# A change to a kernel

A Trainium2 kernel in raw Bass. Each change is traced through the code before it is run; then its result is given, and at the end why.

## The inputs

From the reference program:

~~~python
D_MODEL = 1024
BATCH = 1
SEQ = 2048
DEPTH = 2
N_META = 16
BLOCK = 128
ROPE_THETA = 10000.0
NORM_EPS = 1e-6
NEG_INF = -1e30
A_HEADS = 16
A_KV_HEADS = 2
A_HEAD_DIM = D_MODEL // A_HEADS
A_GROUP = A_HEADS // A_KV_HEADS
A_WINDOW = 128
A_Q_W = A_HEADS * A_HEAD_DIM
A_KV_W = A_KV_HEADS * A_HEAD_DIM
A_QKV = A_Q_W + 2 * A_KV_W
B_HEADS = 16
B_NOPE = 64
B_ROPE = 32
B_V = 64
B_Q_RANK = D_MODEL // 4
B_KV_RANK = D_MODEL // 8
B_IN = B_Q_RANK + B_KV_RANK + B_ROPE
N_GROUPS = 4
EXPERTS_PER_GROUP = 8
N_EXPERTS = N_GROUPS * EXPERTS_PER_GROUP
TOP_K = 2
D_EXPERT = D_MODEL // 4
MOE_BLOCK = 128
N_A_LAYERS = (DEPTH + 1) // 2
N_B_LAYERS = DEPTH // 2
kernel_name = "hybrid_swa_sink_mla_hier_moe_meta"
_drawn_inputs = setup_inputs
def setup_inputs(seed: int = 0) -> dict:
    key = jax.random.key(seed)
    ks = iter(jax.random.split(key, 32))
    f32 = jnp.float32
    def nrm(shape):
        return jax.random.normal(next(ks), shape, f32)
    def dense(shape, fan_in):
        return nrm(shape) * (fan_in ** -0.5)
    def gain(shape):
        return 1.0 + 0.02 * nrm(shape)
    return {
        "x": nrm((BATCH, SEQ, D_MODEL)),
        "meta_tokens": nrm((N_META, D_MODEL)),
        "attn_norm": gain((DEPTH, D_MODEL)),
        "ffn_norm": gain((DEPTH, D_MODEL)),
        "final_norm": gain((D_MODEL,)),
        "a_w_qkv": dense((N_A_LAYERS, D_MODEL, A_QKV), D_MODEL),
        "a_b_qkv": 0.02 * nrm((N_A_LAYERS, A_QKV)),
        "a_sinks": 0.5 * nrm((N_A_LAYERS, A_HEADS)),
        "a_w_o": dense((N_A_LAYERS, A_Q_W, D_MODEL), A_Q_W),
        "a_b_o": 0.02 * nrm((N_A_LAYERS, D_MODEL)),
        "b_w_in": dense((N_B_LAYERS, D_MODEL, B_IN), D_MODEL),
        "b_q_norm": gain((N_B_LAYERS, B_Q_RANK)),
        "b_kv_norm": gain((N_B_LAYERS, B_KV_RANK)),
        "b_w_uq": dense((N_B_LAYERS, B_Q_RANK, B_HEADS * (B_NOPE + B_ROPE)), B_Q_RANK),
        "b_w_ukv": dense((N_B_LAYERS, B_KV_RANK, B_HEADS * (B_NOPE + B_V)), B_KV_RANK),
        "b_w_o": dense((N_B_LAYERS, B_HEADS * B_V, D_MODEL), B_HEADS * B_V),
        "moe_w_group": dense((DEPTH, D_MODEL, N_GROUPS), D_MODEL),
        "moe_b_group": 0.01 * nrm((DEPTH, N_GROUPS)),
        "moe_w_router": dense((DEPTH, D_MODEL, N_EXPERTS), D_MODEL),
        "moe_b_router": 0.01 * nrm((DEPTH, N_EXPERTS)),
        "moe_w_gate": dense((DEPTH, N_EXPERTS, D_MODEL, D_EXPERT), D_MODEL),
        "moe_w_up": dense((DEPTH, N_EXPERTS, D_MODEL, D_EXPERT), D_MODEL),
        "moe_w_down": dense((DEPTH, N_EXPERTS, D_EXPERT, D_MODEL), D_EXPERT),
    }
def setup_inputs(seed=0):
    import zlib
    import numpy as np
    out = dict(_drawn_inputs(seed))
    spreads = {}
    factors = {'final_norm': 2.877,
     'a_sinks': 6.854,
     'b_q_norm': 5.696,
     'b_kv_norm': 6.176,
     'moe_b_group': 3.599}
    for name, (base, spread) in spreads.items():
        noise = np.random.default_rng([zlib.crc32(name.encode()), seed]).standard_normal(out[name].shape)
        drawn = base * np.exp(spread * noise) if base else spread * noise
        out[name] = __import__('jax').numpy.asarray(drawn.astype(out[name].dtype))
    for name, factor in factors.items():
        out[name] = (out[name] * factor).astype(out[name].dtype)
    return out
~~~

## The kernel

This version passes the check below. Parts that the changes do not touch are left out, as marked.

~~~python
import math
from contextlib import ExitStack
import concourse.bass as bass
import numpy as np
from concourse import mybir
F32 = mybir.dt.float32
F32R = mybir.dt.float32r
BF16 = mybir.dt.bfloat16
I32 = mybir.dt.int32
U32 = mybir.dt.uint32
ALU = mybir.AluOpType
ACT = mybir.ActivationFunctionType
AX = mybir.AxisListType
P = 128
D = 1024
DC = D // P
SEQ = 2048
META = 16
NT = 1 + SEQ // P
ROWS = NT * P
# ... lines 21 to 32 left out
GROUPS, PER, EXPERTS = 4, 8, 32
FE = D // 4
FC = FE // P
CAP = 160
OVER = -(-(KEYS - CAP) // P)
STRIDE = CAP + OVER * P
SLOTS = EXPERTS * STRIDE + 2 * P
TC = [(0, P), (P, CAP - P)]
EARLY = 10
BEYOND = 2 * KEYS // P
assert CAP > P and BEYOND == EXPERTS
class At:
    def __init__(self, turn, c, unroll=2):
        self.turn, self.c, self.unroll = turn, c, unroll
    def back(self, k):
        return At(self.turn, self.c - k, self.unroll)
# ... lines 49 to 51 left out
    def live(self, total=NT):
        return self.turn is not None or 0 <= self.c < total
    def after(self, k):
        return self.turn is not None or self.c >= k
# ... lines 56 to 67 left out
    def count(self, per, more):
        return self.n * per + more
def over_steps(eng, first, last, loop_from, loop_to, body, unroll=2):
# ... lines 71 to 89 left out
    def sem(self, name):
        self.taken.append(self.nc.alloc_semaphore(f"{self.tag}_{name}"))
        return self.taken[-1]
# ... lines 93 to 100 left out
def bcast(vec, n):
    return vec.rearrange("(a n) -> a n", a=1).to_broadcast([P, n])
def attention_a(nc, io, dram):
    with ExitStack() as ctx:
# ... lines 105 to 112 left out
        ident = s.sb("ident", [P, P])
# ... lines 114 to 142 left out
        oT = s.sb("oT", [P, 2, DC * P])
# ... lines 144 to 147 left out
        S = s.ps("S", [P, 2, 2, 512])
        PT = s.ps("PT", [P, 2, 512])
        O = s.ps("O", [P, 512])
        consts, early = s.sem("consts"), s.sem("early")
        zeroed = s.sem("zeroed")
# ... lines 153 to 159 left out
        flipped_x = s.sem("flipped_x")
# ... lines 161 to 168 left out
        scored = s.sem("scored")
# ... lines 170 to 181 left out
        NCONST = 3
        def live(n):
            return 0 <= n < NT
# ... lines 185 to 188 left out
        with nc.Block() as block:
            @block.sync
            def _(sp):
# ... lines 192 to 215 left out
                sp.dma_start(bqkv[:, :], bcast(io["a_b_qkv"][0, :], QKV)).then_inc(consts, 16)
                sp.dma_start(sinks[:, :], bcast(io["a_sinks"][0, :], HEADS)).then_inc(consts, 16)
                sp.dma_start(mask[:, :, :], io["mask_a"].rearrange("(t p) k -> p t k", p=P)).then_inc(consts, 16)
# ... lines 219 to 233 left out
                for b in range(2):
                    sp.wait_ge(o_out[b], 16 * ((NT + 1 - b) // 2))
            @block.gpsimd
            def _(pool):
# ... lines 238 to 242 left out
                pool.drain().then_inc(zeroed, 1)
                pool.wait_ge(consts, 16 * NCONST)
# ... lines 245 to 299 left out
            def _(act):
                def high(n, b):
                    act.wait_ge(flipped_x, 2 * n + 1 + b)
                    if n >= 1:
                        act.wait_ge(projected, 3 * n)
                    nc.scalar.copy(x_hi[:, 4 * b:4 * b + 4, :].rearrange("p c t -> p (c t)"), PRJ[:, :]).then_inc(x_high, 1)
                def square(n):
                    act.wait_ge(x_in[n % 2], 16 * (n // 2 + 1))
                    if n == 0:
                        act.wait_ge(zeroed, 1)
# ... lines 310 to 313 left out
                def raise_q(n, b):
                    act.wait_ge(flipped_qk, 3 * n + 1 + b)
                    if n >= 2:
                        act.wait_ge(scored, PAIRS * (n - 1))
                    nc.scalar.copy(q_hi[:, n % 2, 4 * b:4 * b + 4, :].rearrange("p c t -> p (c t)"), PRJ[:, :]).then_inc(qk_high, 1)
                def raise_k(n):
                    act.wait_ge(flipped_qk, 3 * n + 3)
                    if n == 0:
                        act.wait_ge(zeroed, 1)
                        for r in range(4):
                            nc.scalar.copy(k_hi[:, r, 0:META], PRJ[:, 0:META])
                    if n >= 3:
                        act.wait_ge(scored, PAIRS * (n - 2))
                    nc.scalar.copy(k_hi[:, (n + 1) % 4, META:META + P], PRJ[:, 0:P])
                    nc.scalar.copy(k_hi[:, n % 4, META + P:BAND], PRJ[:, 0:P]).then_inc(qk_high, 1)
# ... lines 329 to 336 left out
                act.wait_ge(early, 32)
# ... lines 338 to 347 left out
                for q in range(NP + 6):
# ... lines 349 to 367 left out
                    if 0 <= u < NP:
                        H, i = divmod(u, 4)
                        if i % 2:
# ... lines 371 to 373 left out
                            nc.scalar.copy(pT[:, u % 3, :], PT[:, 1, :]).then_inc(copied_act, 1)
# ... lines 375 to 377 left out
            def _(dve):
# ... lines 379 to 425 left out
                def keep_o(H):
# ... lines 427 to 430 left out
                    nc.vector.tensor_copy(oT[:, n % 2, 512 * b:512 * b + 512], O[:, :]).then_inc(o_ready, 1)
                dve.wait_ge(early, 32)
# ... lines 433 to 438 left out
                dve.wait_ge(consts, 16 * NCONST)
# ... lines 440 to 447 left out
                for q in range(NP + 8):
# ... lines 449 to 451 left out
                    if q < NP:
                        H, i = divmod(q, 4)
                        dve.wait_ge(scored, q + 1)
# ... lines 455 to 482 left out
            def _(pe):
                pe.wait_ge(early, 32)
                def flip_x(n, b):
# ... lines 486 to 489 left out
                    if b == 0:
                        pe.wait_ge(x_in[n % 2], 16 * (n // 2 + 1))
                        if n == 0:
                            pe.wait_ge(zeroed, 1)
                    for c in range(4):
                        last = nc.tensor.transpose(PRJ[:, P * c:P * c + P], x[:, n % 2, 512 * b + P * c:512 * b + P * c + P], ident[:, :])
                    last.then_inc(flipped_x, 1)
# ... lines 497 to 520 left out
                def flip_k(n):
                    pe.wait_ge(roped, 2 * n + 2)
                    pe.wait_ge(qk_low, 3 * n + 2)
                    nc.tensor.transpose(PRJ[:, 0:P], qr[:, QW:], ident[:, :]).then_inc(flipped_qk, 1)
# ... lines 525 to 536 left out
                for q in range(NP + 7):
                    n, k = divmod(q, PAIRS)
                    if q < NP:
                        if k == 0:
                            pe.wait_ge(qk_low, 3 * n + 3)
                            if n == 0:
                                pe.wait_ge(zeroed, 1)
# ... lines 544 to 549 left out
                        last.then_inc(scored, 1)
                    job(n, k)
                    u = q - 6
                    if 0 <= u < NP:
# ... lines 554 to 563 left out
                        if i == 3:
                            pe.wait_ge(scaled, 3 * H + 3)
                            pe.wait_ge(copied_dve, 3 * H + 2)
                            nc.tensor.transpose(PT[:, 0, 0:P], pmeta[:, H % 2, :], ident[:, :]).then_inc(flipped, 1)
# ... lines 568 to 592 left out
def project_and_route(nc, io, dram, keep, layer):
    with ExitStack() as ctx:
        s = Space(nc, ctx, f"pr{layer}")
        first = layer == 0
        NL = GROUPS + EXPERTS
        skip = 0 if first else 1
        T = NT - skip
        loop_to = T - 1 - (T - 1 - 4) % 2
        def part(t):
            return t[P * skip:t.shape[0], :]
        wo = s.sb("wo", [P, 4, D])
        wo_hi, wo_lo = s.sb("wo_hi", [P, DC, D], F32R), s.sb("wo_lo", [P, DC, D], F32R)
        wr = s.sb("wr", [P, DC, NL])
        br = s.sb("br", [P, NL])
        bo = s.sb("bo", [P, D])
        gain = s.sb("gain", [P, D])
        ident = s.sb("ident", [P, P])
        half = s.sb("half", [P, 1])
        iota = s.sb("iota", [P, EXPERTS])
        base = s.sb("base", [P, EXPERTS])
        tri = s.sb("tri", [P, 2 * P], BF16)
        zero = s.sb("zero", [P, D])
        free = s.sb("free", [P, SLOTS // P, 2], I32)
        o = s.sb("o", [P, 2, D])
        res = s.sb("res", [P, 2, D])
        info = s.sb("info", [P, NT, 7])
# ... lines 619 to 622 left out
        xn = s.sb("xn", [P, 2, D])
        o_hi, o_lo = s.sb("o_hi", [P, 2, DC, P], F32R), s.sb("o_lo", [P, 2, DC, P], F32R)
        xT = s.sb("xT", [P, DC, P])
# ... lines 626 to 629 left out
        gexp = s.sb("gexp", [P, GROUPS])
        gsum = s.sb("gsum", [P, 1])
        gid = s.sb("gid", [P, 2])
        ghot = s.sb("ghot", [P, GROUPS])
        picked = s.sb("picked", [P, GROUPS, PER])
# ... lines 635 to 643 left out
        run = s.sb("run", [P, EXPERTS])
# ... lines 645 to 648 left out
        rowi = s.sb("rowi", [P, 2, 2, 2], I32)
        cnt = s.sb("cnt", [P, EXPERTS + 1])
        PR = s.ps("PR", [P, 2, 512])
        TX = s.ps("TX", [P, 2, 512])
# ... lines 653 to 659 stand in the diff
        zeroed = s.sem("zeroed")
        cleared = s.sem("cleared")
        held = s.sem("held")
        o_in = s.sems("o_in", 2)
# ... lines 664 to 672 left out
        flipped_x = s.sem("flipped_x")
        copied_x = s.sem("copied_x")
        scored = s.sem("scored")
        logits = s.sem("logits")
        gexped = s.sem("gexped")
        emaxed = s.sem("emaxed")
# ... lines 679 to 682 left out
        placed = s.sem("placed")
        scattered = s.sems("scattered", 2)
        h_out = s.sems("h_out", 2)
        xn_out = s.sems("xn_out", 2)
# ... lines 687 to 694 stand in the diff
                        for g in range(2):
                            at = QW // 2 * g + HD * c
# ... lines 697 to 720 stand in the diff
                    if i.after(1):
                        sp.dma_start(o[:, i.slot, :], rows(part(dram["oT"]), i)).then_inc(o_in[i.slot], 16)
                    if i.after(2):
                        sp.wait_ge(h_ready, i.back(2).count(2, 2))
                    if not first:
                        sp.dma_start(res[:, i.slot, :], rows(part(dram["h"]), i)).then_inc(res_in[i.slot], 16)
                    elif i.turn is None and i.c == 0:
# ... lines 728 to 739 stand in the diff
                        sp.wait_ge(xn_ready, j.count(1, 1))
                        sp.dma_start(rows(part(dram["xn"]), j), xn[:, j.slot, :]).then_inc(xn_out[j.slot], 16)
                over_steps(sp, 0, 1 + T, 4, loop_to, step)
                for b in range(2):
                    sp.wait_ge(h_out[b], 16 * ((T + 1 - b) // 2))
                    sp.wait_ge(xn_out[b], 16 * ((T + 1 - b) // 2))
            @block.gpsimd
            def _(pool):
                nc.gpsimd.memset(half[:, :], -0.5)
                nc.gpsimd.memset(zero[:, :], 0.0)
                nc.gpsimd.memset(free[:, :, 0], ROWS)
                nc.gpsimd.memset(free[:, :, 1], 2 * ROWS)
# ... lines 752 to 762 stand in the diff
                def step(i):
                    if i.turn is None and i.c == 0 and first:
                        bias(i)
                    if i.live(T):
                        pool.wait_ge(squared, i.count(1, 1))
                        pool.sem_inc(held, 1)
                        nc.gpsimd.tensor_scalar(rstd[:, i.slot:i.slot + 1], ssq[:, i.slot:i.slot + 1], 1.0 / D, EPS, ALU.mult, ALU.add)
                        pool.drain()
                        nc.gpsimd.tensor_tensor(rstd[:, i.slot:i.slot + 1], rstd[:, i.slot:i.slot + 1], half[:, :], ALU.pow).then_inc(rstd_ready, 1)
# ... lines 772 to 777 stand in the diff
                        for k in range(2):
                            pool.indirect_dma_start(dram["slot"], bass.IndirectOffsetOnAxis(ap=desti[:, j.slot, k:k + 1], axis=0),
                                                    rowi[:, j.slot, k, :], None).then_inc(scattered[j.slot], 16)
                over_steps(pool, 0, 2 + T, 4, loop_to, step)
                for b in range(2):
                    pool.wait_ge(scattered[b], 32 * ((T + 1 - b) // 2))
            @block.scalar
            def _(act):
                def split(i):
                    for b in range(2):
                        if b == 0:
                            act.wait_ge(o_in[i.slot], (i.uses + 1) * 16)
                            if i.after(2):
                                act.wait_ge(projected, i.back(2).count(2, 2))
                        nc.scalar.copy(o_hi[:, i.slot, 4 * b:4 * b + 4, :].rearrange("p c t -> p (c t)"),
                                       o[:, i.slot, 512 * b:512 * b + 512]).then_inc(o_high, 1)
                split(At(None, 0))
# ... lines 795 to 802 stand in the diff
                        act.drain().then_inc(gexped, 1)
                        act.wait_ge(emaxed, k.count(1, 1))
# ... lines 805 to 814 stand in the diff
                    if i.live(T):
                        act.wait_ge(h_ready, i.count(2, 2))
                        nc.scalar.activation(hsq[:, :], h[:, i.slot, :], ACT.Square, accum_out=ssq[:, i.slot:i.slot + 1])
                        act.drain().then_inc(squared, 1)
                over_steps(act, 0, 2 + T, 4, loop_to, step)
            @block.vector
            def _(dve):
# ... lines 822 to 825 left out
                        dve.wait_ge(o_high, i.count(2, 1 + b))
                        low_part(o_lo[:, i.slot, 4 * b:4 * b + 4, :].rearrange("p c t -> p (c t)"), o[:, i.slot, 512 * b:512 * b + 512],
                                 o_hi[:, i.slot, 4 * b:4 * b + 4, :].rearrange("p c t -> p (c t)")).then_inc(o_split, 1)
                split(At(None, 0))
# ... lines 830 to 839 stand in the diff
                    dve.drain()
                    nc.vector.max(gmax[:, :], lg[:, 0:8])
                    dve.drain()
# ... lines 843 to 849 left out
                    nc.vector.tensor_scalar(ghot[:, :], iota[:, 0:GROUPS], gid[:, 0:1], None, ALU.is_equal)
                    dve.drain()
                    nc.vector.tensor_tensor(picked[:, :, :], lg[:, 8:8 + EXPERTS].rearrange("p (g e) -> p g e", e=PER),
                                            ghot[:, :].unsqueeze(2).to_broadcast([P, GROUPS, PER]), ALU.mult)
# ... lines 854 to 859 left out
                    dve.drain().then_inc(emaxed, 1)
# ... lines 861 to 866 left out
                    about = info[:, skip:NT, :][:, tile_at(j), :].rearrange("p a k -> p (a k)")
                    for k in range(2):
                        nc.vector.tensor_scalar(hot[:, j.slot, k, :], iota[:, :], eid[:, k:k + 1], about[:, 0:1],
# ... lines 870 to 878 left out
                    nc.vector.tensor_scalar(keep["weights"][:, skip:NT, :][:, tile_at(j), :].rearrange("p a k -> p (a k)"), eexp[:, :], esum[:, :], None, ALU.mult)
# ... lines 880 to 896 left out
                def step(i):
                    j = i.back(1)
                    if j.live(T):
# ... lines 900 to 902 left out
                        nc.vector.scalar_tensor_tensor(out=xn[:, j.slot, :], in0=h[:, j.slot, :], scalar=rstd[:, j.slot:j.slot + 1],
                                                       in1=gain[:, :], op0=ALU.mult, op1=ALU.mult).then_inc(xn_ready, 1)
# ... lines 905 to 920 left out
                    if i.back(2).live(T):
                        place_tile(i.back(2))
                over_steps(dve, 0, 2 + T, 4, loop_to, step)
                nc.vector.tensor_tensor(cnt[:, 0:EXPERTS], run[:, :], base[:, :], ALU.subtract)
# ... lines 925 to 929 left out
                nc.vector.tensor_copy(keep["counts"][:, :], cnt[:, :])
                dve.drain()
            @block.tensor
            def _(pe):
# ... lines 934 to 946 left out
                for c in range(DC):
                    pe.wait_ge(w_split, c + 1)
                    for b in range(2):
# ... lines 950 to 956 stand in the diff
                    j = i.back(1)
                    if j.live(T):
                        pe.wait_ge(xn_ready, j.count(1, 1))
                        for b in range(2):
                            if j.after(1):
                                pe.wait_ge(copied_x, j.back(1).count(2, 1 + b))
                            for c in range(4 * b, 4 * b + 4):
                                last = nc.tensor.transpose(TX[:, b, P * (c % 4):P * (c % 4) + P], xn[:, j.slot, P * c:P * c + P], ident[:, :])
                            last.then_inc(flipped_x, 1)
# ... lines 966 to 984 stand in the diff
        s = Space(nc, ctx, f"ex{layer}")
        REST = CAP - P
        QN = P // REST
        QD4 = D // QN
        ident = s.sb("ident", [P, P])
# ... lines 990 to 997 left out
        first = s.sb("first", [1, BEYOND])
# ... lines 999 to 1002 left out
        slot = s.sb("slot", [P, 4, 2, 2], I32)
# ... lines 1004 to 1007 left out
        xT = s.sb("xT", [P, 2, DC, CAP])
# ... lines 1009 to 1013 left out
        T = s.ps("T", [P, 2, 512])
# ... lines 1015 to 1017 left out
        early, consts = s.sem("early"), s.sem("consts")
# ... lines 1019 to 1043 left out
        with nc.Block() as block:
            @block.sync
            def _(sp):
# ... lines 1047 to 1052 left out
                def step(e):
                    if e.c == 0 and e.turn is None:
                        slots_of(e)
                        sp.dma_start(quarter[:, :], io["quarter"]).then_inc(early, 16)
                        sp.dma_start(ident[:, :], io["ident"]).then_inc(consts, 16)
                        slots_of(e.back(-1))
                        sp.dma_start(index[:, :], io["iota"][0:1, :]).then_inc(consts, 16)
                    if e.back(-2).live(EXPERTS):
                        slots_of(e.back(-2))
                    if e.live(EXPERTS):
                        if e.after(4):
                            sp.wait_ge(gated, e.back(4).count(1, 1))
                        sp.dma_start(wg[:, e.slot4, :, :],
                                     pick3(io["moe_w_gate"][layer].rearrange("e (c p) f -> e p c f", p=P), e)).then_inc(gu_in[e.slot4], 16)
                        sp.dma_start(wu[:, e.slot4, :, :],
                                     pick3(io["moe_w_up"][layer].rearrange("e (c p) f -> e p c f", p=P), e)).then_inc(gu_in[e.slot4], 16)
                    if layer == 1 and (e.c in (2, 3, 4, 5) if e.turn is None else e.c == 6):
                        t = (e.c + 4) if e.turn is None else e.turn
                        at = slice(t, t + 1) if e.turn is None else bass.ds(t, 1)
                        sp.dma_start(keep["h"][:, at, :].rearrange("p a d -> p (a d)"),
                                     dram["h"][P:ROWS, :].rearrange("(t p) d -> t p d", p=P)[at, :, :].rearrange("a p d -> (a p) d")
                                     ).then_inc(keep["h_in"], 16)
                    f = e.back(1)
                    if f.live(EXPERTS):
                        if f.after(4):
                            sp.wait_ge(downed, f.back(4).count(3, 3))
                        sp.dma_start(wd[:, f.slot4, :, :],
                                     pick3(io["moe_w_down"][layer].rearrange("e (c p) f -> e p c f", p=P), f)).then_inc(d_in[f.slot4], 16)
                over_steps(sp, 0, 1 + EXPERTS, 6, EXPERTS - 2, step, unroll=4)
            @block.gpsimd
            def _(pool):
                def gather(e):
# ... lines 1085 to 1088 left out
                    pool.indirect_dma_start(x[:, e.slot4, :], None, dram["xn"],
                                            bass.IndirectOffsetOnAxis(ap=grow[:, e.slot4, 0:1], axis=0)).then_inc(x_in[e.slot4], 16)
                    pool.indirect_dma_start(xr[:, e.slot4, :], None, xn_parts,
                                            bass.IndirectOffsetOnAxis(ap=grow[:, e.slot4, 1:2], axis=0)).then_inc(xr_in[e.slot4], 16)
                def step(e):
# ... lines 1094 to 1099 left out
                    if f.live(EXPERTS):
# ... lines 1101 to 1104 left out
                        pool.indirect_dma_start(dram["y"], bass.IndirectOffsetOnAxis(ap=prow[:, f.slot4, 0:1], axis=0),
                                                y[:, f.slot, :], None, bounds_check=2 * ROWS - 1, oob_is_err=False).then_inc(y_out[f.slot], 16)
                        pool.indirect_dma_start(y_parts, bass.IndirectOffsetOnAxis(ap=prow[:, f.slot4, 1:2], axis=0),
                                                yr[:, f.slot, :], None, bounds_check=QN * 2 * ROWS - 1, oob_is_err=False).then_inc(y_out[f.slot], 16)
# ... lines 1109 to 1112 left out
            def _(act):
                def step(e):
                    if e.live(EXPERTS):
                        act.wait_ge(flipped, e.count(3, 1))
                        nc.scalar.copy(xT[:, e.slot, 0:4, 0:P], T[:, e.c % 2, :].rearrange("p (c t) -> p c t", t=P)).then_inc(x_act, 1)
                        act.wait_ge(flipped, e.count(3, 3))
                        nc.scalar.copy(xT[:, e.slot, :, P:CAP].rearrange("p (j k) t -> p k j t", k=DC // QN),
                                       T[:, e.c % 2, 0:P * DC // QN].rearrange("p (k j t) -> p k j t", j=QN, t=REST)).then_inc(x_act, 1)
                    f, g = e.back(1), e.back(2)
                    if g.live(EXPERTS):
# ... lines 1123 to 1125 left out
                        nc.scalar.copy(wd_hi[:, :, :].rearrange("p c f -> p (c f)"), wd[:, g.slot4, :, :].rearrange("p c f -> p (c f)")).then_inc(d_high, 1)
# ... lines 1127 to 1131 left out
                    if g.live(EXPERTS):
# ... lines 1133 to 1135 left out
                        nc.scalar.copy(y[:, g.slot, 0:512], Y[:, g.c % 2, :]).then_inc(y_act, 1)
                        act.wait_ge(downed, g.count(3, 3))
                        nc.scalar.copy(yr[:, g.slot, :], Y[:, g.c % 2, 0:QD4]).then_inc(y_act, 1)
                over_steps(act, 0, 2 + EXPERTS, 4, EXPERTS, step, unroll=4)
            @block.vector
            def _(dve):
                def low_part(low, whole, high):
                    return nc.vector.tensor_tensor(low, whole, high.bitcast(F32), ALU.subtract)
                dve.wait_ge(early, 16)
# ... lines 1145 to 1162 left out
                def list_beyond(k):
                    counts, listed = keep["counts"][0:1, 0:EXPERTS], keep["extra"]
                    if k == 1:
                        dve.wait_ge(consts, 32)
# ... lines 1167 to 1195 left out
                def step(e):
# ... lines 1197 to 1202 left out
                    if e.live(EXPERTS):
                        dve.wait_ge(flipped, e.count(3, 2))
                        nc.vector.tensor_copy(xT[:, e.slot, 4:8, 0:P], T[:, (1 + e.c) % 2, :].rearrange("p (c t) -> p c t", t=P)).then_inc(x_dve, 1)
# ... lines 1206 to 1231 left out
            def _(pe):
                pe.wait_ge(consts, 32)
# ... lines 1234 to 1284 left out
def combine_and_project_b(nc, io, dram, keep):
    with ExitStack() as ctx:
# ... lines 1287 to 1294 left out
        gain = s.sb("gain", [P, D])
        gq = s.sb("gq", [P, QR])
        gkv = s.sb("gkv", [P, KVR])
        ident = s.sb("ident", [P, P])
# ... lines 1299 to 1305 left out
        xn = s.sb("xn", [P, D])
# ... lines 1307 to 1355 left out
        with nc.Block() as block:
            @block.sync
            def _(sp):
# ... lines 1359 to 1369 left out
                sp.dma_start(gain[:, :], bcast(io["attn_norm"][1, :], D)).then_inc(gain_in, 16)
                sp.dma_start(ident[:, :], io["ident"]).then_inc(ident_in, 16)
                for cc in range(0, DC, 4):
                    sp.dma_start(win[:, cc:cc + 4, :], io["b_w_in"][0].rearrange("(c p) n -> p c n", p=P)[:, cc:cc + 4, :]).then_inc(win_in[cc // 4], 16)
                sp.dma_start(gq[:, :], bcast(io["b_q_norm"][0, :], QR)).then_inc(norms_in, 16)
                sp.dma_start(gkv[:, :], bcast(io["b_kv_norm"][0, :], KVR)).then_inc(norms_in, 16)
# ... lines 1376 to 1527 left out
                        w = keep["weights"][:, :, k][:, tile_at(i)]
# ... lines 1529 to 1676 left out
def attention_b(nc, io, dram):
# ... lines 1678 to 1718 left out
    with ExitStack() as ctx:
        s = Space(nc, ctx, "ab")
        ident = s.sb("ident", [P, P])
# ... lines 1722 to 1734 left out
        S = s.ps("S", [P, 2, 512])
        O = s.ps("O", [P, 2, 512])
        W = s.ps("W", [P, 2, 2, 512])
        consts = s.sem("consts")
        cleared = s.sem("cleared")
# ... lines 1740 to 1746 left out
        scored = s.sem("scored")
# ... lines 1748 to 1770 left out
        with nc.Block() as block:
            @block.sync
            def _(sp):
# ... lines 1774 to 1786 left out
                oT = dram["oT"].rearrange("(n r) d -> r n d", r=P)
# ... lines 1788 to 1795 left out
                sp.dma_start(mask[:, :], io["mask_b"]).then_inc(consts, 16)
                sp.dma_start(ident[:, :], io["ident"]).then_inc(consts, 16)
                sp.dma_start(maskT[:, :], io["mask_bT"]).then_inc(consts, 16)
# ... lines 1799 to 1816 left out
            def _(pool):
# ... lines 1818 to 1820 left out
                for b in range(2):
                    for h in range(2):
                        nc.gpsimd.memset(k_hi[QD:QD + 1, b, h, :].bitcast(F32), 1.0)
                    pool.drain().then_inc(cleared, 1)
# ... lines 1825 to 1853 left out
            def _(act):
                def raise_(p, i):
# ... lines 1856 to 1860 left out
                    nc.scalar.copy(hi, lo.bitcast(F32)).then_inc(high, 1)
                for i in range(8):
                    raise_(0, i)
                for U in range(NU):
# ... lines 1865 to 1869 left out
                    for h in range(2):
                        act.wait_ge(scored, 2 * U + h + 1)
# ... lines 1872 to 1880 left out
            def _(dve):
                dve.wait_ge(cleared, 1)
# ... lines 1883 to 1918 left out
            def _(pe):
                pe.wait_ge(consts, 16 * 4)
                pe.wait_ge(cleared, 1)
                def score(U):
# ... lines 1923 to 1925 left out
                    if U == opens[1, 0]:
                        pe.wait_ge(cleared, 2)
# ... lines 1928 to 1931 left out
                    for h in range(2):
# ... lines 1933 to 1940 left out
                        last.then_inc(scored, 1)
# ... lines 1942 to 2013 left out
def expert_block(nc, io, dram, layer, e, start):
    with ExitStack() as ctx:
        s = Space(nc, ctx, f"eb{layer}")
        ident = s.sb("ident", [P, P])
# ... lines 2018 to 2020 left out
        slot = s.sb("slot", [P, 2], I32)
        x = s.sb("x", [P, D])
        xT = s.sb("xT", [P, DC, P])
# ... lines 2024 to 2026 left out
        T = s.ps("T", [P, 2, 512])
# ... lines 2028 to 2035 left out
        with nc.Block() as block:
            @block.sync
            def _(sp):
                sp.dma_start(slot[:, :], dram["slot"][bass.ds(start, P), :]).then_inc(slot_in, 16)
                sp.dma_start(ident[:, :], io["ident"]).then_inc(ident_in, 16)
                for w, name in ((wg, "moe_w_gate"), (wu, "moe_w_up")):
                    sp.dma_start(w[:, :, :].rearrange("p c f -> p (c f)"),
                                 of_expert(io[name][layer].rearrange("e (p c) f -> e p (c f)", c=DC))).then_inc(gu_in, 16)
                sp.dma_start(wd[:, :, :].rearrange("p c f -> p (c f)"),
                             of_expert(io["moe_w_down"][layer].rearrange("e (p c) f -> e p (c f)", c=FC))).then_inc(d_in, 16)
            @block.gpsimd
            def _(pool):
                pool.wait_ge(slot_in, 16)
                pool.indirect_dma_start(x[:, :], None, dram["xn"], bass.IndirectOffsetOnAxis(ap=slot[:, 0:1], axis=0)).then_inc(x_in, 16)
                pool.wait_ge(y_ready, 2)
                pool.indirect_dma_start(dram["y"], bass.IndirectOffsetOnAxis(ap=slot[:, 1:2], axis=0), y[:, :], None,
                                        bounds_check=2 * ROWS - 1, oob_is_err=False).then_inc(y_out, 16)
                pool.wait_ge(y_out, 16)
            @block.scalar
            def _(act):
                for b in range(2):
                    act.wait_ge(flipped, b + 1)
                    nc.scalar.copy(xT[:, 4 * b:4 * b + 4, :].rearrange("p c t -> p (c t)"), T[:, b, :]).then_inc(copied, 1)
# ... lines 2059 to 2061 left out
                nc.scalar.copy(y[:, 0:512], Y[:, 0, :]).then_inc(y_ready, 1)
# ... lines 2063 to 2092 left out
def finish(nc, io, dram, keep, out):
    with ExitStack() as ctx:
        s = Space(nc, ctx, "fi")
        gain = s.sb("gain", [P, D])
# ... lines 2097 to 2102 left out
        xn = s.sb("xn", [P, 4, D])
        consts = s.sem("consts")
# ... lines 2105 to 2116 left out
        with nc.Block() as block:
            @block.sync
            def _(sp):
                sp.dma_start(gain[:, :], bcast(io["final_norm"], D)).then_inc(consts, 16)
# ... lines 2121 to 2127 left out
                for t in range(NB):
# ... lines 2129 to 2131 left out
                    sp.dma_start(out[P * t:P * t + P, :], xn[:, t % 4, :]).then_inc(xn_out[t % 4], 16)
# ... lines 2133 to 2151 left out
            def _(dve):
                def combine(t):
                    if t == 0:
                        dve.wait_ge(keep["h_in"], 16 * EARLY)
# ... lines 2156 to 2159 left out
                        nc.vector.scalar_tensor_tensor(out=residual(t), in0=y[:, t % DEEP, k, :], scalar=keep["weights"][:, t + 1, k:k + 1],
                                                       in1=residual(t), op0=ALU.mult, op1=ALU.add)
# ... lines 2162 to 2169 left out
                dve.wait_ge(consts, 16)
# ... lines 2171 to 2175 left out
def program(nc, io, out):
    dram = {}
    def scratch(name, shape, dt=F32):
        dram[name] = nc.dram_tensor(f"scratch_{name}", shape, dt, kind="Internal").ap()
# ... lines 2180 to 2188 left out
    with ExitStack() as ctx:
        s = Space(nc, ctx, "keep")
        keep = {"weights": s.sb("weights", [P, NT, 2]), "counts": s.sb("counts", [P, EXPERTS + 1]),
                "extra": s.sb("extra", [P, 1 + 2 * BEYOND], I32), "bias_in": s.sem("bias_in"), "h_in": s.sem("h_in")}
# ... lines 2193 to 2203 left out
INPUTS = ["x", "meta_tokens", "attn_norm", "ffn_norm", "final_norm", "a_w_qkv", "a_b_qkv", "a_sinks", "a_w_o", "a_b_o",
          "b_w_in", "b_q_norm", "b_kv_norm", "b_w_uq", "b_w_ukv", "b_w_o", "moe_w_group", "moe_b_group",
          "moe_w_router", "moe_b_router", "moe_w_gate", "moe_w_up", "moe_w_down"]
def shape_constants():
    pos = np.zeros((NT, P), np.float32)
    pos[0, :META] = np.arange(META)
    pos[1:] = META + np.arange(SEQ).reshape(NT - 1, P)
    def table(dim):
        inv = (1.0 / (np.float32(10000.0) ** (np.arange(0, dim, 2, dtype=np.float32) / np.float32(dim)))).astype(np.float32)
        ang = (pos.reshape(-1, 1) * inv[None, :]).astype(np.float32)
        cos, sin = np.cos(ang).astype(np.float32), np.sin(ang).astype(np.float32)
        return np.concatenate([cos, cos, -sin, sin], axis=1)
    bf = np.dtype("bfloat16")
    q, k = np.arange(P)[:, None], np.arange(P)[None, :]
    mask = np.full((3, P, BAND), MASKED, np.float32)
    mask[1:, :, 0:META] = 0
    mask[2, :, META:META + P] = np.where(k > q, 0, MASKED)
    mask[:, :, META + P:] = np.where(k <= q, 0, MASKED)
    pad = (np.arange(ROWS) >= META) & (np.arange(ROWS) < P)
    info = np.zeros((ROWS, 7), np.float32)
    info[:, 0] = 1 - pad
    info[:, 1] = np.where(pad, EXPERTS * STRIDE + np.arange(ROWS) % P, 0)
    info[:, 2] = np.where(pad, EXPERTS * STRIDE + P + np.arange(ROWS) % P, 0)
    info[:, 3] = info[:, 5] = np.arange(ROWS)
    info[:, 4], info[:, 6] = 2 * np.arange(ROWS), 2 * np.arange(ROWS) + 1
    return {
        "ident": np.eye(P, dtype=np.float32),
        "identb": np.eye(P).astype(bf),
        "cs_a": table(HD),
        "cs_b": table(ROPE),
        "mask_a": mask.reshape(3 * P, BAND),
        "mask_b": np.where(k <= q, 0, MASKED).astype(bf),
        "mask_bT": np.where(q <= k, 0, MASKED).astype(bf),
        "ones_tri": np.concatenate([(q < k).astype(np.float32), np.ones((P, P), np.float32)], axis=1).astype(bf),
# ... lines 2238 to 2244 stand in the diff
    from concourse.bass_utils import run_bass_kernel_spmd as run
    nc = bacc.Bacc("TRN2", target_bir_lowering=False, num_devices=1)
# ... lines 2247 to 2252 stand in the diff
    out = nc.dram_tensor("out", (1, SEQ, D), F32, kind="ExternalOutput").ap()
    program(nc, io, out)
    r = run(nc, [arrays], core_ids=[0])
    return r.results[0]["out"]
~~~

## The check

Each version is built for the chip and then run in the instruction-level simulator with its race detector on. The run must end, and the outputs must be finite and agree with the reference within bounds. A version can fail by a data race, a semaphore race, a deadlock, NaN or inf, wrong values, a read of memory that it has not written, or a refusal by the build. The simulator fills memory that was never written with NaN and refuses most reads of bytes that still belong to an earlier tile. The race detector takes semaphore waits and drains, with what follows from them, as order. Queue order serves between TensorE's matmuls and transposes, except in the row-tile case below; on another engine it does not order a compute instruction's write after an earlier compute instruction's read, whatever the distance. It also counts as data races, when nothing orders them, two engines on one PSUM bank and 32-partition quadrant, reads included; two matmuls from different row tiles of one tiling mode into one bank and quadrant; and two Pool instructions in which different Q7 cores both read or both write the same 16 partitions, the cores being counted from each operand's start partition. A wait on an engine's compute instruction covers its earlier compute instructions. Most reads of SBUF or PSUM bytes last written under another tensor's name are refused, padding included.

## Change 1, to the kernel above

~~~diff
--- before.py
+++ after.py
@@ -653,7 +653,8 @@
         LG = s.ps("LG", [P, 512])
         RK = s.ps("RK", [P, 512])
         consts = s.sem("consts")
-        NCONST = 9 if first else 8
+        early = s.sem("early")
+        NEARLY = 3 if first else 2
         w_in = s.sems("w_in", 4)
         w_high, w_split = s.sem("w_high"), s.sem("w_split")
         NCLEAR = 4 if first else 1
@@ -687,8 +688,7 @@
         with nc.Block() as block:
             @block.sync
             def _(sp):
-                sp.dma_start(o[:, 0, :], part(dram["oT"])[0:P, :]).then_inc(o_in[0], 16)
-                for c in range(DC):
+                def weights(c):
                     if c >= 4:
                         sp.wait_ge(w_split, c - 3)
                     if first:
@@ -697,24 +697,20 @@
                             sp.dma_start(wo[HD * g:HD * g + HD, c % 4, :], io["a_w_o"][0, at:at + HD, :]).then_inc(w_in[c % 4], 16)
                     else:
                         sp.dma_start(wo[:, c % 4, :], io["b_w_o"][0, P * c:P * c + P, :]).then_inc(w_in[c % 4], 16)
-                    if c == 3:
-                        sp.dma_start(gain[:, :], bcast(io["ffn_norm"][layer, :], D)).then_inc(consts, 16)
-                        sp.dma_start(ident[:, :], io["ident"]).then_inc(consts, 16)
-                        sp.dma_start(iota[:, :], io["iota"]).then_inc(consts, 16)
-                        sp.dma_start(info[:, :, :], io["info"].rearrange("(t p) a -> p t a", p=P)).then_inc(consts, 16)
-                        sp.dma_start(base[:, :], io["base"]).then_inc(consts, 16)
-                        sp.dma_start(tri[:, :], io["ones_tri"]).then_inc(consts, 16)
-                        sp.dma_start(wr[:, :, 0:GROUPS], io["moe_w_group"][layer, :, :].rearrange("(c p) n -> p c n", p=P)).then_inc(consts, 16)
-                        sp.dma_start(wr[:, :, GROUPS:NL], io["moe_w_router"][layer, :, :].rearrange("(c p) n -> p c n", p=P)).then_inc(consts, 16)
-                sp.wait_ge(zeroed, 1)
-                sp.dma_start(dram["slot"].rearrange("(p n) a -> p n a", p=P), free[:, :, :]).then_inc(cleared, 16)
-                if first:
-                    sp.dma_start(bo[:, :], bcast(io["a_b_o"][0, :], D)).then_inc(consts, 16)
-                    sp.dma_start(dram["xn"][ROWS:ROWS + P, :], zero[:, :]).then_inc(cleared, 16)
-                    for k in range(2):
-                        sp.dma_start(dram["y"][P * k:P * k + P, :], zero[:, :]).then_inc(cleared, 16)
-                sp.dma_start(br[:, 0:GROUPS], bcast(io["moe_b_group"][layer, :], GROUPS)).then_inc(keep["bias_in"], 16)
-                sp.dma_start(br[:, GROUPS:NL], bcast(io["moe_b_router"][layer, :], EXPERTS)).then_inc(keep["bias_in"], 16)
+                def lists():
+                    sp.wait_ge(zeroed, 1)
+                    sp.dma_start(wr[:, :, :].rearrange("p c n -> p (c n)"), io["router"][layer, :, :]).then_inc(consts, 16)
+                    sp.dma_start(br[:, 0:GROUPS], bcast(io["moe_b_group"][layer, :], GROUPS)).then_inc(keep["bias_in"], 16)
+                    sp.dma_start(br[:, GROUPS:NL], bcast(io["moe_b_router"][layer, :], EXPERTS)).then_inc(keep["bias_in"], 16)
+                    sp.dma_start(iota[:, :], io["iota"]).then_inc(consts, 16)
+                    sp.dma_start(info[:, :, :].rearrange("p t a -> p (t a)"), io["info"]).then_inc(consts, 16)
+                    sp.dma_start(base[:, :], io["base"]).then_inc(consts, 16)
+                    sp.dma_start(tri[:, :], io["ones_tri"]).then_inc(consts, 16)
+                    sp.dma_start(dram["slot"].rearrange("(p n) a -> p n a", p=P), free[:, :, :]).then_inc(cleared, 16)
+                    if first:
+                        sp.dma_start(dram["xn"][ROWS:ROWS + P, :], zero[:, :]).then_inc(cleared, 16)
+                        for k in range(2):
+                            sp.dma_start(dram["y"][P * k:P * k + P, :], zero[:, :]).then_inc(cleared, 16)
                 def load(i):
                     if i.after(2):
                         sp.wait_ge(o_split, i.back(2).count(2, 2))
@@ -728,12 +724,24 @@
                         sp.dma_start(res[0:META, 0, :], io["meta_tokens"]).then_inc(res_in[0], 16)
                     else:
                         sp.dma_start(res[:, i.slot, :], rows(io["x"], i.back(1))).then_inc(res_in[i.slot], 16)
+                sp.dma_start(o[:, 0, :], part(dram["oT"])[0:P, :]).then_inc(o_in[0], 16)
+                for c in range(4):
+                    weights(c)
                 def step(i):
                     if i.turn is None and i.c == 0:
+                        sp.wait_ge(zeroed, 1)
                         load(i)
+                        if first:
+                            sp.dma_start(bo[:, :], bcast(io["a_b_o"][0, :], D)).then_inc(early, 16)
+                        for c in range(4, DC):
+                            weights(c)
+                        sp.dma_start(gain[:, :], bcast(io["ffn_norm"][layer, :], D)).then_inc(early, 16)
+                        sp.dma_start(ident[:, :], io["ident"]).then_inc(early, 16)
                     j = i.back(1)
                     if i.back(-1).live(T):
                         load(i.back(-1))
+                    if i.turn is None and i.c == 0:
+                        lists()
                     if j.live(T):
                         sp.wait_ge(h_ready, j.count(2, 2))
                         sp.dma_start(rows(part(dram["h"]), j), h[:, j.slot, :]).then_inc(h_out[j.slot], 16)
@@ -752,11 +760,8 @@
                 nc.gpsimd.memset(res[:, 0, :], 0.0)
                 nc.gpsimd.memset(lg[:, :], -3e38)
                 pool.drain().then_inc(zeroed, 1)
-                pool.wait_ge(zeroed, 1)
-                pool.wait_ge(consts, 16 * NCONST)
-                nc.gpsimd.tensor_copy(run[:, :], base[:, :])
-                pool.drain().then_inc(zeroed, 1)
-                pool.wait_ge(cleared, 16 * NCLEAR)
+                if first:
+                    pool.wait_ge(early, 16 * NEARLY)
                 def bias(i):
                     pool.wait_ge(res_in[i.slot], (i.uses + 1) * 16)
                     nc.gpsimd.tensor_tensor(res[:, i.slot, :], res[:, i.slot, :], bo[:, :], ALU.add).then_inc(biased, 1)
@@ -772,6 +777,11 @@
                     if i.back(-1).live(T) and first:
                         bias(i.back(-1))
                     j = i.back(2)
+                    if j.turn is None and j.c == -1:
+                        pool.wait_ge(consts, 16 * 5)
+                        nc.gpsimd.tensor_copy(run[:, :], base[:, :])
+                        pool.drain().then_inc(zeroed, 1)
+                        pool.wait_ge(cleared, 16 * NCLEAR)
                     if j.live(T):
                         pool.wait_ge(placed, j.count(1, 1))
                         pool.sem_inc(held, 1)
@@ -795,8 +805,14 @@
                 for c in range(DC):
                     act.wait_ge(w_in[c % 4], 16 * (2 if first else 1) * (c // 4 + 1))
                     nc.scalar.copy(wo_hi[:, c, :], wo[:, c % 4, :]).then_inc(w_high, 1)
+                def keep_x(j):
+                    for b in range(2):
+                        act.wait_ge(flipped_x, j.count(2, 1 + b))
+                        nc.scalar.copy(xT[:, 4 * b:4 * b + 4, :].rearrange("p c t -> p (c t)"), TX[:, b, :]).then_inc(copied_x, 1)
                 def step(i):
                     k = i.back(2)
+                    if i.turn is None and i.c >= T and i.back(1).live(T):
+                        keep_x(i.back(1))
                     if k.live(T):
                         act.wait_ge(logits, k.count(1, 1))
                         nc.scalar.activation(gexp[:, :], lg[:, 0:GROUPS], ACT.Exp, bias=gneg[:, :], accum_out=gsum[:, :])
@@ -805,10 +821,8 @@
                         nc.scalar.activation(eexp[:, :], emax[:, 0:2], ACT.Exp, bias=eneg[:, :], accum_out=esum[:, :])
                         act.drain().then_inc(eexped, 1)
                     j = i.back(1)
-                    if j.live(T):
-                        for b in range(2):
-                            act.wait_ge(flipped_x, j.count(2, 1 + b))
-                            nc.scalar.copy(xT[:, 4 * b:4 * b + 4, :].rearrange("p c t -> p (c t)"), TX[:, b, :]).then_inc(copied_x, 1)
+                    if i.live(T) and j.live(T):
+                        keep_x(j)
                     n = i.back(-1)
                     if n.live(T):
                         split(n)
@@ -830,10 +844,12 @@
                 for c in range(DC):
                     dve.wait_ge(w_high, c + 1)
                     low_part(wo_lo[:, c, :], wo[:, c % 4, :], wo_hi[:, c, :]).then_inc(w_split, 1)
-                dve.wait_ge(consts, 16 * NCONST)
-                dve.wait_ge(keep["bias_in"], 32 * (layer + 1))
-                dve.wait_ge(zeroed, 2)
+                dve.wait_ge(early, 16 * NEARLY)
                 def route(j):
+                    if j.turn is None and j.c == 0:
+                        dve.wait_ge(consts, 16 * 5)
+                        dve.wait_ge(keep["bias_in"], 32 * (layer + 1))
+                        dve.wait_ge(zeroed, 2)
                     dve.wait_ge(scored, j.count(1, 1))
                     nc.vector.tensor_tensor(lg[:, 0:GROUPS], LG[:, 0:GROUPS], br[:, 0:GROUPS], ALU.add)
                     nc.vector.tensor_tensor(lg[:, 8:8 + EXPERTS], LG[:, GROUPS:NL], br[:, GROUPS:NL], ALU.add)
@@ -950,7 +966,16 @@
                         last = products(At(None, 0), b, c)
                         if c == DC - 1:
                             last.then_inc(projected, 1)
-                pe.wait_ge(consts, 16 * NCONST)
+                pe.wait_ge(early, 16 * NEARLY)
+                def logit(j):
+                    if j.turn is None and j.c == 0:
+                        pe.wait_ge(consts, 16 * 5)
+                    pe.wait_ge(copied_x, j.count(2, 2))
+                    if j.after(1):
+                        pe.wait_ge(emaxed, j.count(1, 0))
+                    for c in range(DC):
+                        last = nc.tensor.matmul(LG[:, 0:NL], xT[:, c, :], wr[:, c, :], start=(c == 0), stop=(c == DC - 1))
+                    last.then_inc(scored, 1)
                 def step(i):
                     if i.live(T):
                         half(i, 0)
@@ -966,19 +991,16 @@
                     if i.live(T):
                         half(i, 1)
                     k = i.back(2)
+                    if i.turn is None and i.c >= T and j.live(T):
+                        logit(j)
                     if k.live(T):
                         pe.wait_ge(chosen, k.count(1, 1))
                         if k.after(1):
                             pe.wait_ge(placed, k.count(1, 0))
                         nc.tensor.matmul(RK[:, 0:EXPERTS], tri[:, 0:P], both[:, k.slot, :], start=True, stop=True)
                         nc.tensor.matmul(RK[:, EXPERTS:2 * EXPERTS], tri[:, P:2 * P], both[:, k.slot, :], start=True, stop=True).then_inc(ranked, 1)
-                    if j.live(T):
-                        pe.wait_ge(copied_x, j.count(2, 2))
-                        if j.after(1):
-                            pe.wait_ge(emaxed, j.count(1, 0))
-                        for c in range(DC):
-                            last = nc.tensor.matmul(LG[:, 0:NL], xT[:, c, :], wr[:, c, :], start=(c == 0), stop=(c == DC - 1))
-                        last.then_inc(scored, 1)
+                    if i.live(T) and j.live(T):
+                        logit(j)
                 over_steps(pe, 1, 2 + T, 4, loop_to, step)
 def experts(nc, io, dram, keep, layer):
     with ExitStack() as ctx:
@@ -2238,7 +2260,7 @@
         "quarter": (np.arange(P, dtype=np.float32) // (CAP - P)).astype(np.float32).reshape(P, 1),
         "iota": np.tile(np.arange(EXPERTS, dtype=np.float32), (P, 1)),
         "base": np.tile(np.arange(EXPERTS, dtype=np.float32) * STRIDE, (P, 1)),
-        "info": info,
+        "info": info.reshape(NT, P, 7).transpose(1, 0, 2).reshape(P, 7 * NT),
     }
 def kernel(**inputs):
     import concourse.bacc as bacc
@@ -2247,6 +2269,8 @@
     arrays = {name: np.ascontiguousarray(inputs[name]) for name in INPUTS}
     arrays["x"] = arrays["x"].reshape(SEQ, D)
     arrays["gain_a"] = np.ascontiguousarray(arrays["attn_norm"][0].reshape(DC, P).T)
+    router = np.concatenate([arrays["moe_w_group"], arrays["moe_w_router"]], axis=2)
+    arrays["router"] = np.ascontiguousarray(router.reshape(2, DC, P, -1).transpose(0, 2, 1, 3).reshape(2, P, -1))
     arrays.update(shape_constants())
     arrays = {f"in_{k}": a for k, a in arrays.items()}
     io = {k[3:]: nc.dram_tensor(k, a.shape, mybir.dt.from_np(a.dtype), kind="ExternalInput").ap() for k, a in arrays.items()}
~~~

### Trace

1. The diff in order.
- Semaphores: `NCONST` (9 or 8) goes; `early` with `NEARLY` (3 or 2) comes.
- SP prologue: the weight loop becomes `weights(c)`. The small tables move to `lists()`. `wr` is one DMA from `io["router"]`, and `info` is one flat DMA.
- SP step 0: waits for `zeroed`, then `load(0)`, `bo`, weights 4 to 7, `gain`, `ident`, `load(1)`, `lists()`.
- Pool: the start-up waits go, and the `run` copy and the `cleared` wait move into step 1.
- ScalarE: `keep_x` is factored out and goes before the exps of tile T-2 at step T.
- VectorE: `early` before the steps; `consts`, `bias_in` and `zeroed` 2 in `route(0)`.
- PE: `early` before the steps; `logit` waits for `consts` at tile 0 and precedes the rank matmuls at step T.
- Host: `info` is permuted and `router` is built.

2. Semaphore counts. `early` receives `bo` (first layer only), `gain`, `ident`: 48 or 32, equal to `16 * NEARLY`. `consts` receives `wr`, `iota`, `info`, `base`, `tri`: 80, equal to `16 * 5`. Both waits ask for the whole total, so no partial DMA completion can satisfy them; the Trainium skill's DMA page says only the full count means landed data. `cleared` gets 1+1+2 = 4 DMAs in the first layer and 1 in the second, equal to `NCLEAR`. `bias_in` gets 32 a layer, waited as `32 * (layer + 1)`.

3. Start-up cycle? VectorE waits for `early` after its `w_split` loop. SP issues `gain` and `ident` after `weights(4..7)`, which wait for `w_split` 1 to 4. Those come from the VectorE loop before the `early` wait, fed by `w_high` from ScalarE, which waits only for `w_in`. Chunk c=4 reuses `wo` slot 0 after `w_split` 1, which also follows ScalarE's read through `w_high`. `zeroed` 1 comes from Pool before any Pool wait. In layer 0, Pool then waits for `early` 48, which SP reaches with nothing from Pool but `zeroed` 1. No cycle here.

4. Memory that Pool memsets: `half`, `zero`, `free`, `res[:, 0, :]`, `lg`. SP writes `res` slot 0 in `load(0)` after `sp.wait_ge(zeroed, 1)`; the drain carrying that increment covers the memset. `free` and `zero` are read by DMAs in `lists()`, later still. `lg` is written by VectorE in `route(0)` after `zeroed` 2, so columns 4 to 7 read by `max` are initialised. `half` is read by Pool itself after `pool.drain()`. The removed self-wait on `zeroed` is therefore not missed.

5. Tables read before landing? `gain` is read for `xn`, after VectorE's `early`; `ident` by the transposes, after PE's `early`; `bo` by `bias(0)`, after Pool's `early` in the first layer. `wr` is first read in `logit(0)` at PE step 1, after `consts` 80; `tri` follows at step 2 on the same queue. `iota`, `info` and `br` are read in `route`, after both waits. `base` is read by Pool after its own `consts` wait, and by VectorE at the end. VectorE lines 905 to 920 are left out; the printed names give them no evident need of `consts`.

6. Pool step 1: `j = i.back(2)` has c = -1 and `turn` None exactly once, since the loop starts at 4. Before it Pool waits for `squared` of tile 1 and, in the first layer, for `res_in` of tile 2. Then `run` is copied, `zeroed` becomes 2, and `cleared` is awaited. The first scatter is at step 2, after that wait, so the slot fill cannot overwrite it. Does `route(0)` block `squared` of tile 1? That needs `h_ready` of tile 1. If `route(0)` ran before the residual of tile 1 on VectorE, it would be a cycle; the call is left out. In the old ScalarE order, exp(0) also followed square(1). Since the exp results feed the routing weights, that order already needs h(1) early enough if they are awaited inside `route`. SP `load(2)` needs only `o_split` and `h_ready` of tile 0, and `lists()` was issued at step 0, so nothing there needs routing.

7. Tail arithmetic. T=17 gives `loop_to` 16; T=16 gives 14. Step T is static. At c=T `i.live(T)` is false and tile T-1 is live, so only the new first branch runs. At T+1 tile T is dead. For c<T and in the loop only the old position runs. Each tile gets exactly one `keep_x` and one `logit`.

8. xT at step T: `keep_x(T-1)` no longer follows the wait for `logits(T-2)`. Can it overwrite `xT` while `logit(T-2)` reads? PE issues `logit(T-2)` at the end of step T-1 and the transposes of T-1 at step T. `act.wait_ge(flipped_x, j.count(2, 1 + b))` waits for those later PE instructions. The Trainium skill's TensorE page says matmuls complete in program order, so the reads are done and the write is ordered.

9. LG at step T: `logit(T-1)` still waits `emaxed` for T-1 tiles, after VectorE's reads of the T-2 logits. RK is another bank, and its `chosen` and `placed` waits are unchanged. The swap shares no bank.

10. Cycle at step T? ScalarE now waits for the transposes of T-1, hence `xn_ready(T-1)`, before exp(T-2). If VectorE routed T-2 at the end of step T-1, waiting for its exps before xn(T-1), this would deadlock. If it routes T-2 in step T after xn(T-1), the chain runs: xn, transposes, `keep_x`, exp(T-2), with `emaxed` releasing `logit(T-1)`, then `chosen`, rank, place. The call lies in lines 905 to 920. The printed stages put exp, rank, `place_tile` and scatter of tile i-2 all in step i, and VectorE's step opens with xn of i-1. This points to the second order, though the two slots of `hot` leave a doubt. In that order the hoist also frees logits from waiting behind `chosen`.

11. Layouts. `router` is [2, 1024, 36], reshaped to [2, 8, 128, 36], permuted to [2, 128, 8, 36] and flattened to 288 columns: `wr[p, c, n]` gets row 128c+p, groups first, as `LG[:, 0:GROUPS]` expects. `info` [17, 128, 7] becomes [128, 119], matching `p (t a)`. Both SBUF views are contiguous, and dtypes match. No tile is added.

12. Weighing. Counts, initial contents, `xT` reuse, banks and layouts close. The riskiest access is the hoisted write of `xT`, closed by the wait on `flipped_x`. What remains is a possible wait cycle at step T, hanging on an unseen call order that the printed stages favour as safe. The forecast is a pass, with deadlock as the main alternative.

Verdict before the run: it passes the check (chance of passing: 82 in 100).

### Result

The version passed the check. It also gave the right result on a Trainium2 chip.

## Why change 1 passed

A near version failed with a data race:

~~~text
RaceCondition: Single-core race (core 0)
WRITE(pr1_res) without proper synchronization with prior op WRITE(pr1_res) which is Pool instruction #1215, but this WRITE is only synchronized with Pool instructions through #1210. The current op is SDMA packets on HWDGE queue of SP (qSPDynamicHW) engines 0,1,2,3,4,5,6,7,8,9,10,11,12,13,14,15 (#606 on engine 0).
Prior Instruction I-26378 :  PL Memset out=[dt.float32@pr1_res_set:[[2048, 128], [1, 1024]]] mode=Const constant=0 
[cut]
~~~

From that version to this one:

~~~diff
--- before.py
+++ after.py
@@ -730,6 +730,5 @@
                 def step(i):
                     if i.turn is None and i.c == 0:
-                        if first:
-                            sp.wait_ge(zeroed, 1)
+                        sp.wait_ge(zeroed, 1)
                         load(i)
                         if first:
~~~

The change moves `load(0)` ahead of the fill DMAs, whose `sp.wait_ge(zeroed, 1)` used to precede every load. `load(0)` starts a DMA into `res` slot 0, while Pool clears the same bytes with `nc.gpsimd.memset(res[:, 0, :], 0.0)` in both layers. The new `sp.wait_ge(zeroed, 1)` before `load(i)` orders them, since `pool.drain().then_inc(zeroed, 1)` follows the memset.

The near version kept that wait only under `if first:`. Its message names `pr1_res`, a `Pool` memset I-26378 and an SP DMA synchronized with Pool only through #1210, short of #1215. That is the second layer, where nothing ordered the two writes; the later wait in `lists()` came too late. The rule is in the check: semaphore waits and drains, with what follows from them, make order. On a chip such a memset could land over loaded residual rows; not run there.

The other moves hold. `early` reaches 48 or 32, `consts` reaches 80, and the hoisted `keep_x` waits for `flipped_x`, which follows the earlier tile's logit matmuls on PE; the Trainium skill's TensorE page says matmuls complete in program order.

The trace in hindsight. The forecast was right. Step 4 decided it: it found the memset of `res[:, 0, :]` and closed it with the wait before `load(0)`, with no layer condition, though step 12 ranked the `xT` write as riskier. Step 3 is false where it says ScalarE "waits only for `w_in`": `split(At(None, 0))` first waits for `o_in[0]` at 16, harmless because SP issues that DMA first. Steps 6 and 10 left a wait cycle open on left-out lines 905 to 920, and step 10 guessed the call order; the passing runs in simulator and on chip show no such hang. Step 5 also leaned on those lines for uses of `consts`.

To carry over. When a load is moved ahead of a start-up wait in code shared by several layers, check for each layer that the load still waits for the memset of the same buffer, above all where the wait sits under a layer condition.
